# Two-layer network: attention, gated recurrence, product-key experts, second attention, gated MLP

A Trainium2 kernel in raw Bass, and a series of changes to it. Each change is traced through the code, then its result is given.

The kernel is written with explicit semaphores: the tensor engine fills two rings of three PSUM banks, `pa` (emptied by the scalar engine, `a_full`/`a_free`) and `pb` (emptied by the vector engine, `b_full`/`b_free`). `JOBS_A` and `JOBS_B` list the banks each job takes, and `ends` turns them into running totals, so a `b_free` wait for `B_END["o1"]` means that every bank through that job has been emptied. In the expert part the gpsimd engine copies 8 indices at a time into `iru` or `irv` and starts indirect DMAs into the rings `ur` and `vr_`, with credits on `u_free` and `v_free` and completion on `u_full[s]` and `v_full[s]`. On the vector engine `step` and `emptied` each make the engine wait for the instruction just issued. The Trainium skill's page "PSUM — Partial Sum Buffer" states that the VectorE queue is strict FIFO, so a landed increment of a later vector instruction also covers the vector instructions in front of it.

## The inputs

The reference program's inputs, by name, type and shape:

~~~text
x: float32 [1, 512, 1024]
meta_tokens: float32 [16, 1024]
mix_norm_w: float32 [1, 1024]
w_in: float32 [1, 1024, 3584]
rec_lb_logits: float32 [2, 512]
rec_norm_w: float32 [1, 4, 128]
diff_lambda_q1: float32 [1, 64]
diff_lambda_k1: float32 [1, 64]
diff_lambda_q2: float32 [1, 64]
diff_lambda_k2: float32 [1, 64]
diff_subln_w: float32 [1, 128]
w_out: float32 [1, 1024, 1024]
ffn_norm_w: float32 [1, 1024]
peer_w_query: float32 [1, 1024, 2048]
peer_subkeys: float32 [1, 8, 2, 128, 128]
peer_u: float32 [1, 16384, 1024]
peer_v: float32 [1, 16384, 1024]
final_norm_w: float32 [1024]
norm_g_2: float32 [1, 1024]
w_in_2: float32 [1, 1024, 5632]
sgu_ln_g_2: float32 [1, 8, 64]
sgu_ln_b_2: float32 [1, 8, 64]
w_spatial_2: float32 [1, 8, 128, 128]
b_spatial_2: float32 [1, 8, 128]
w_up_a_2: float32 [1, 512, 1024]
w_up_b_2: float32 [1, 512, 1024]
w_out_2: float32 [1, 1024, 1024]
final_norm_g_2: float32 [1024]
~~~

## The kernel

This version passes the check below. Parts that the changes do not touch are left out, as marked.

~~~python
from contextlib import ExitStack
import numpy as np
import concourse.bass as bass
from concourse import mybir
ALU = mybir.AluOpType
ACT = mybir.ActivationFunctionType
AXX = mybir.AxisListType.X
F32 = mybir.dt.float32
U32 = mybir.dt.uint32
I32 = mybir.dt.int32
P = 128
D = 1024
KT = D // P
SEQ = 512
NB = SEQ // P
NM = 16
T = NM + SEQ
W = 512
HA, DH = 4, 64
HR = 4
LEVELS = 7
HP = 8
NK = 128
TOP = 16
SLOTS = HP * TOP
RING = 8
H2, DH2 = 8, 64
NG, GC = 8, 64
EPS = 1e-6
NEG = -1e30
FMIN = -3.4028234663852886e38
LAM0 = 0.2
RA = RB = 3
CHUNKS = ["ak", "av", "rf", "ri", "aq", "rq", "rg", "o0", "o1", "p0", "p1", "p2", "p3",
          "q2", "k2", "v2", "za", "ub", "vb", "zb", "ga0", "ga1", "gb0", "gb1", "up0", "up1", "w0", "w1"]
WIN_AT = {"aq": 0, "ak": 1, "av": 2, "rq": 3, "rf": 4, "ri": 5, "rg": 6}
WIN2_AT = {n: i for i, n in enumerate(["q2", "k2", "v2", "za", "ub", "vb", "zb", "ga0", "ga1", "gb0", "gb1"])}
JOBS_A = [("ak", 5), ("av", 5), ("rf", 5), ("ri", 5), ("aq", 4), ("rq", 4), ("rg", 4)]
JOBS_B = [("trA", 10), ("rotk", 5), ("rotq", 4)]
for _b in range(NB):
    for _h in range(HA):
        JOBS_B.append((f"s{_b}{_h}", 4 if _b == NB - 1 else 2))
        JOBS_A.append((f"wt{_b}{_h}", 2 if _b == NB - 1 else 1))
        JOBS_A.append((f"o{_b}{_h}", 1))
JOBS_B += [(f"lv{l}", NB) for l in range(LEVELS + 1)]
JOBS_A += [("kdt", NB + 1)]
JOBS_B += [("st_m", 1)]
for _b in range(NB):
    JOBS_A += [(f"ro{_b}", 1)]
    JOBS_B += [(f"st{_b}", 1)] * (_b < NB - 1)
JOBS_B += [("mixt", 2 * NB), ("o0", NB), ("o1", NB)]
# ... lines 52 to 66 left out
def ends(jobs):
    at, out = 0, {}
    for name, n in jobs:
        at += n
        out[name] = at
    return out
A_END = ends(JOBS_A)
B_END = ends(JOBS_B)
class Arena:
    def __init__(self, tensor, at, end):
        self.tensor, self.at, self.end = tensor, at, end
    def take(self, n):
        ap = self.tensor[:, self.at:self.at + n]
        self.at += n
        assert self.at <= self.end, (self.at, self.end)
        return ap
def cut(ap, *dims):
    names = "abcd"[:len(dims)]
    return ap.rearrange(f"p ({' '.join(names)}) -> p {' '.join(names)}", **dict(zip(names, dims)))
def build(nc, t, out):
    ctx = ExitStack()
    with ctx:
        def sb(name, words, dt=F32):
            return ctx.enter_context(nc.sbuf_tensor(name, [P, words], dt))
        def sem(name):
            return ctx.enter_context(nc.semaphore(name))
        pa = [ctx.enter_context(nc.psum_tensor(f"pa{i}", [P, 512], F32)) for i in range(RA)]
        pb = [ctx.enter_context(nc.psum_tensor(f"pb{i}", [P, 512], F32)) for i in range(RB)]
        py = [ctx.enter_context(nc.psum_tensor(f"py{i}", [P, 512], F32)) for i in range(2)]
# ... lines 96 to 99 left out
        KB = 256
# ... lines 101 to 148 left out
        AT = cut(p1.take(NB * W), NB, W)
        o_rec = cut(p1.take(NB * W), NB, W)
        S = p1.take(W)
# ... lines 152 to 168 left out
        skT = cut(p2.take(2 * HP * NK), 2 * HP, NK)
        tk = Arena(area, word(_xnt), word(_xnt) + 8192)
        sc = cut(p2.take(NB * 2 * HP * NK), NB, 2 * HP, NK)
        ur = cut(p2.take(RING * D), RING, D)
        vr_ = cut(p2.take(RING * D), RING, D)
        ffnw = p2.take(D)
        dg = cut(p2.take(RING * P), RING, P)
        hid = cut(tk.take(2 * SLOTS), 2, SLOTS)
        idxu = cut(tk.take(2 * SLOTS).bitcast(I32), 2, SLOTS)
        iru = cut(p2.take(2 * RING).bitcast(I32), 2, RING)
        irv = cut(p2.take(2 * RING).bitcast(I32), 2, RING)
        d8 = p2.take(RING)
        dots = tk.take(SLOTS)
        gate = cut(tk.take(2 * SLOTS), 2, SLOTS)
        sv = cut(tk.take(2 * HP * TOP), 2 * HP, TOP)
        si = cut(tk.take(2 * HP * TOP).bitcast(U32), 2 * HP, TOP)
        sif = cut(tk.take(2 * HP * TOP), 2 * HP, TOP)
        s2 = tk.take(NK)
        cand = cut(tk.take(HP * TOP * TOP), HP, TOP, TOP)
        c2 = tk.take(TOP * TOP)
# ... lines 189 to 264 left out
        CP = 16 * 2
        CQ = 16 * 4
        @block.sync
        def _(sp):
# ... lines 269 to 275 left out
            for n, c in enumerate(CHUNKS):
                slot = wbuf[:, n % 2, :, :]
                if n >= 2:
# ... lines 279 to 281 left out
                    else:
                        sp.wait_ge(b_full, B_END[last])
                if c in WIN_AT:
                    src = [(0, t["w_in"][:, W * WIN_AT[c]:W * (WIN_AT[c] + 1)], slot)]
# ... lines 286 to 301 left out
                if c == "p0":
                    sp.wait_ge(b_free, B_END["o1"])
                    sp.dma_start(skT, t["skT"]).then_inc(ld_p, 16)
                    sp.dma_start(ffnw, t["ffnw"].broadcast_to([P, D])).then_inc(ld_p, 16)
# ... lines 306 to 318 left out
        def _(pe):
            na, nb, nw, wl = [0], [0], [0], [0, 0]
            def a_bank():
                n = na[0]
                if n >= RA:
                    pe.wait_ge(a_free, n - RA + 1)
                na[0] += 1
                return pa[n % RA]
            def b_bank():
                n = nb[0]
                if n >= RB:
                    pe.wait_ge(b_free, n - RB + 1)
                nb[0] += 1
                return pb[n % RB]
            def chunk(n_dma=1):
                n = nw[0]
                wl[n % 2] += 16 * n_dma
                pe.wait_ge(w_in_sem[n % 2], wl[n % 2])
                nw[0] += 1
                return wbuf[:, n % 2, :, :]
            def at(name_a=None, name_b=None):
                if name_a:
                    assert na[0] == A_END[name_a], (name_a, na[0], A_END[name_a])
                if name_b:
                    assert nb[0] == B_END[name_b], (name_b, nb[0], B_END[name_b])
            def mm(o, l, r, start, stop):
                return nc.tensor.matmul(o, l, r, start=start, stop=stop, skip_group_check=True)
            def cols_real(w, src, lo, bank):
                for i in range(4):
                    ps = bank()
                    for k in range(KT):
                        last = mm(ps[:, 0:SEQ], w[:, k, P * i:P * (i + 1)], src[:, k, lo:lo + SEQ], k == 0, k == KT - 1)
                    last.then_inc(a_full, 1)
                return last
            def cols_meta(w):
                ps = a_bank()
                for i in range(4):
                    for k in range(KT):
                        last = mm(ps[:, NM * i:NM * (i + 1)], w[:, k, P * i:P * (i + 1)], aT[:, k, 0:NM],
                                  k == 0, k == KT - 1)
                last.then_inc(a_full, 1)
                return last
            def rows_real(w, src, lo):
                for b in range(NB):
                    ps = a_bank()
                    for k in range(KT):
                        last = mm(ps[:, :], src[:, k, lo + P * b:lo + P * (b + 1)], w[:, k, :], k == 0, k == KT - 1)
                    last.then_inc(a_full, 1)
            def rows_meta(w):
                ps = a_bank()
                for k in range(KT):
                    last = mm(ps[0:NM, :], aT[:, k, 0:NM], w[:, k, :], k == 0, k == KT - 1)
                last.then_inc(a_full, 1)
            pe.wait_ge(ld_c, C1)
            for b in [4] + list(range(NB)):
                n = NM if b == 4 else P
                pe.wait_ge(rows_done, 1 if b == 4 else b + 2)
                for g in range(2):
                    ps = b_bank()
                    for k in range(4):
                        last = nc.tensor.transpose(ps[:, P * k:P * k + n], an[0:n, b, P * (4 * g + k):P * (4 * g + k + 1)],
                                                   ident[0:n, 0:n])
                    last.then_inc(b_full, 1)
            at(name_b="trA")
            pe.wait_ge(b_free, B_END["trA"])
            w = chunk()
            cols_real(w, aT, NM, a_bank)
# ... lines 386 to 390 left out
            for i in range(HA):
                mm(b_bank()[:, 0:SEQ], rotm, raw[:, i, NM:T], True, True).then_inc(b_full, 1)
            ps = b_bank()
            for i in range(HA):
                last = mm(ps[:, NM * i:NM * (i + 1)], rotm, raw[:, i, 0:NM], True, True)
            last.then_inc(b_full, 1)
            at("av", "rotk")
            w = chunk()
# ... lines 399 to 407 left out
            pe.wait_ge(a_free, A_END["aq"])
            for i in range(HA):
                mm(b_bank()[:, 0:SEQ], rotm, raw[:, i, NM:T], True, True).then_inc(b_full, 1)
            w = chunk()
            rows_real(w, aT, NM)
            at("rg", "rotq")
            pe.wait_ge(b_free, B_END["rotq"])
            pairs = [(b, hh) for b in range(NB) for hh in range(HA)]
            def scores(b, hh):
                lo = NM if b == NB - 1 else 0
                for part in range(2):
                    rows = slice(DH * part, DH * (part + 1))
                    mm(b_bank()[:, 0:NM + P * (b + 1) - lo], qT[rows, hh, P * b:P * (b + 1)],
                       kT[rows, hh, lo:NM + P * (b + 1)], True, True).then_inc(b_full, 1)
                for part in range(2 if lo else 0):
                    rows = slice(DH * part, DH * (part + 1))
                    mm(b_bank()[:, 0:NM], qT[rows, hh, P * b:P * (b + 1)], kT[rows, hh, 0:NM],
                       True, True).then_inc(b_full, 1)
            def sums(n, b, hh):
                pe.wait_ge(wt_ready, n + 1)
                ww = wts[:, n % 2, :]
                tiles = [ww[:, 0:P]] + [ww[:, NM + P * j:NM + P * (j + 1)] for j in range(b + 1)]
                for lo in range(0, len(tiles), 4):
                    ps = a_bank()
                    for j, x in enumerate(tiles[lo:lo + 4]):
                        last = nc.tensor.transpose(ps[:, P * j:P * (j + 1)], x, ident)
                    last.then_inc(a_full, 1)
                pe.wait_ge(a_free, A_END[f"wt{b}{hh}"])
                ps = a_bank()
                vcols = slice(P * hh, P * (hh + 1))
                mm(ps[:, 0:P], wT[0:NM, n % 2, 0:P], v[0:NM, 4, vcols], True, False)
                for j in range(b + 1):
                    last = mm(ps[:, 0:P], wT[:, n % 2, P * (j + 1):P * (j + 2)], v[:, j, vcols], False, j == b)
                last.then_inc(a_full, 1)
# ... lines 442 to 447 left out
            for l in range(LEVELS + 1):
                if l < LEVELS:
                    pe.wait_ge(x_ready, l + 1)
                for b in range(NB):
                    ps = b_bank()
                    for hh in range(HR):
# ... lines 454 to 456 left out
                        last = mm(ps[:, P * hh:P * (hh + 1)], left, right, True, True)
                    last.then_inc(b_full, 1)
            at(name_b=f"lv{LEVELS}")
            pe.wait_ge(kd_ready, 1)
# ... lines 461 to 468 left out
            for hh in range(HR):
                c = slice(P * hh, P * (hh + 1))
                last = mm(ps[:, c], kdT[0:NM, 4, c], vr[0:NM, 4, c], True, True)
            last.then_inc(b_full, 1)
            for b in range(NB):
                pe.wait_ge(s_ready, b + 1)
                pe.wait_ge(b_free, B_END[f"lv{LEVELS}"])
                ps = a_bank()
                for hh in range(HR):
# ... lines 478 to 484 left out
                for hh in range(HR):
                    c = slice(P * hh, P * (hh + 1))
                    last = mm(ps[:, c], kdT[:, b, c], vr[:, b, c], True, True)
                last.then_inc(b_full, 1)
            pe.wait_ge(mixrows, 2)
            for src in (o_att, o_rec):
                for b in range(NB):
                    ps = b_bank()
                    for k in range(4):
                        last = nc.tensor.transpose(ps[:, P * k:P * (k + 1)], src[:, b, P * k:P * (k + 1)], ident)
                    last.then_inc(b_full, 1)
            at("ro3", "mixt")
            pe.wait_ge(b_free, B_END["mixt"])
            for j in range(2):
                w = chunk()
                for b in range(NB):
                    ps = b_bank()
                    for k in range(KT):
                        last = mm(ps[:, :], mixT[:, k, P * b:P * (b + 1)], w[:, k, :], k == 0, k == KT - 1)
                    last.then_inc(b_full, 1)
            at(name_b="o1")
            for b in range(NB):
# ... lines 507 to 525 left out
            for b in range(NB):
# ... lines 527 to 530 left out
                with pe.Fori(0, SLOTS // RING) as it:
                    for s in range(RING):
                        if s % 4 == 0:
                            pe.wait_ge(dg_ready, it * 2 + (b * (SLOTS // 4) + s // 4 + 1))
                        pe.wait_ge(v_full[s], it * 16 + (b * (SLOTS // RING) * 16 + 16))
                        for c in range(2):
                            last = nc.tensor.matmul(py[c][:, :], dg[:, s, :], vr_[:, s, W * c:W * (c + 1)],
                                                    start=False, stop=False, skip_group_check=True)
                        last.then_inc(v_free, 1)
                for c in range(2):
                    last = mm(py[c][:, :], zero, h[:, b, W * c:W * (c + 1)], False, True)
                last.then_inc(y_full, 1)
            for b in range(NB):
                pe.wait_ge(rows_done, 5 + b + 1)
                for g in range(2):
                    ps = b_bank()
                    for k in range(4):
                        last = nc.tensor.transpose(ps[:, P * k:P * (k + 1)],
                                                   an2[:, b, P * (4 * g + k):P * (4 * g + k + 1)], ident)
                    last.then_inc(b_full, 1)
            pe.wait_ge(b_free, B_END["trH"])
            for c in CHUNKS[13:24]:
                w = chunk()
# ... lines 554 to 559 left out
            def scores2(b, hh):
                rows = slice(DH2 * (hh % 2), DH2 * (hh % 2 + 1))
                mm(b_bank()[:, 0:P * (b + 1)], q2T[rows, hh // 2, P * b:P * (b + 1)], k2T[rows, hh // 2, 0:P * (b + 1)],
                   True, True).then_inc(b_full, 1)
            scores2(*pairs2[0])
            for n, (b, hh) in enumerate(pairs2):
# ... lines 566 to 580 left out
            for b in range(NB):
                ps = b_bank()
                for g in range(NG):
                    last = mm(ps[:, GC * g:GC * (g + 1)], wsT[:, g, :], vb[:, b, GC * g:GC * (g + 1)], True, True)
                last.then_inc(b_full, 1)
            at(name_b="sgu")
            pe.wait_ge(y_ready, 2)
# ... lines 588 to 595 left out
            for j in range(2):
                w = chunk(2)
                for b in range(NB):
                    for half in range(2):
                        ps = b_bank()
                        for k in range(4):
                            last = mm(ps[:, :], yT[:, 4 * half + k, P * b:P * (b + 1)], w[:, 4 * half + k, :],
                                      k == 0, k == 3)
                        last.then_inc(b_full, 1)
            at(name_b="up1")
            pe.wait_ge(b_free, B_END["up1"])
            for b in range(NB):
                for g in range(2):
# ... lines 609 to 615 left out
            for j in range(2):
                w = chunk()
                for b in range(NB):
                    ps = b_bank()
                    for k in range(KT):
                        last = mm(ps[:, :], mT[:, k, P * b:P * (b + 1)], w[:, k, :], k == 0, k == KT - 1)
                    last.then_inc(b_full, 1)
            at(name_b="w1")
        @block.scalar
        def _(act):
            na, own = [0], [0]
            fn = nc.scalar.activation
            def bank():
                act.wait_ge(a_full, na[0] + 1)
                na[0] += 1
                return pa[(na[0] - 1) % RA]
            def step(ins):
                own[0] += 1
                ins.then_inc(act_s, 1)
                act.wait_ge(act_s, own[0])
            def empty(dst, func=ACT.Copy, cols=slice(0, 512), rows=slice(0, P), scale=1.0, view=None):
                ps = bank()[rows, cols]
                if view:
                    ps = view(ps)
                fn(dst, ps, func, scale=scale).then_inc(a_free, 1)
# ... lines 641 to 657 left out
            empty(raw[:, :, 0:NM], cols=slice(0, HA * NM), view=lambda x: cut(x, HA, NM))
            act.wait_ge(b_free, B_END["trA"])
            for b in range(NB):
                empty(v[:, b, :])
# ... lines 662 to 670 left out
            fn(gm, kmt[:, 0:HR * NM], ACT.Ln).then_inc(g_done, 1)
            act.wait_ge(b_free, B_END["rotk"])
            for i in range(HA):
                empty(raw[:, i, NM:T])
            for i in range(HR):
                empty(_qr[:, SEQ * i:SEQ * (i + 1)], ACT.Silu)
            for b in range(NB):
                empty(rg[:, b, :], ACT.Silu)
            act.wait_ge(b_free, B_END["rotq"])
            n = 0
            for b in range(NB):
# ... lines 682 to 710 left out
            for k in range(2):
                act.wait_ge(ms_done, 2 + k)
                fn(rt[:, 0:16], ss[:, 0:16], ACT.Sqrt).then_inc(rt_done, 1)
            act.wait_ge(b_free, B_END["o1"])
            for b in range(NB):
                last = fn(xn[:, b, :], h[:, b, :], ACT.Square, accum_out=ss[:, b:b + 1])
# ... lines 717 to 748 left out
            for b in range(NB):
                fn(an2[:, b, :], h[:, b, :], ACT.Copy, scale=rs[:, b:b + 1]).then_inc(rows_done, 1)
            act.wait_ge(b_free, B_END["trH"])
            for i in range(4):
                empty(q2T[:, i, :], scale=DH2 ** -0.5)
# ... lines 754 to 766 left out
            for b in range(NB):
                nk = P * (b + 1)
                for hh in range(H2):
# ... lines 770 to 774 left out
                    act.wait_ge(wl_ready, n + 1)
                    fn(e, zs[:, n % 2, 0:nk], ACT.Exp).then_inc(w_ready, 1)
                    empty(w2T[:, n % 2, 0:nk], cols=slice(0, nk))
                    empty(o2[:, b, DH2 * hh:DH2 * (hh + 1)], cols=slice(0, DH2))
# ... lines 779 to 782 left out
            for b in range(NB):
                for g in range(2):
                    empty(mT[:, 4 * g:4 * g + 4, P * b:P * (b + 1)], view=lambda x: cut(x, 4, P))
            act.wait_ge(b_free, B_END["w1"])
            for b in range(NB):
                last = fn(gb[:, b, :], h[:, b, :], ACT.Square, accum_out=ss[:, b:b + 1])
# ... lines 789 to 792 left out
        def _(dve):
            nb_, own = [0], [0]
            V = nc.vector
            def bank():
                dve.wait_ge(b_full, nb_[0] + 1)
                nb_[0] += 1
                return pb[(nb_[0] - 1) % RB]
            def emptied(ins):
                ins.then_inc(b_free, 1)
                dve.wait_ge(b_free, nb_[0])
            def step(ins):
                own[0] += 1
                ins.then_inc(dve_s, 1)
                dve.wait_ge(dve_s, own[0])
            def mean_root(k, n, count):
                V.tensor_scalar(ss[:, 0:n], ss[:, 0:n], 1.0 / count, EPS, ALU.mult, ALU.add).then_inc(ms_done, 1)
                dve.wait_ge(rt_done, k)
                V.reciprocal(rs[:, 0:n], rt[:, 0:n]).then_inc(rs_done, 1)
                dve.wait_ge(rs_done, k)
            def copy_level(l):
                for b in range(NB):
                    emptied(V.copy_predicated(cut(AT[:, b, :], HR, P),
                                              masks[:, l, :].bitcast(I32).unsqueeze(1).broadcast_to([P, HR, P]),
                                              cut(bank()[:, :], HR, P)))
# ... lines 817 to 840 left out
                for g in range(2):
                    ps = cut(bank()[:, :], 4, P)[:, :, 0:n]
                    emptied(V.tensor_tensor(aT[:, 4 * g:4 * g + 4, lo:lo + n], ps,
                                    normw[:, 4 * g:4 * g + 4].unsqueeze(2).broadcast_to([P, 4, n]), ALU.mult))
            dve.wait_ge(a_free, A_END["ak"])
            step(V.tensor_tensor(kT, raw, cosT.unsqueeze(1).broadcast_to([P, HA, T]), ALU.mult))
            for i in range(HA):
                ps = bank()
                step(V.tensor_tensor(St, ps[:, 0:SEQ], sinT[:, NM:T], ALU.mult))
                emptied(V.tensor_tensor(kT[:, i, NM:T], kT[:, i, NM:T], St, ALU.add))
            ps = cut(bank()[:, 0:HA * NM], HA, NM)
            step(V.tensor_tensor(cut(St[:, 0:HA * NM], HA, NM), ps, sinT[:, 0:NM].unsqueeze(1).broadcast_to([P, HA, NM]),
                                 ALU.mult))
            emptied(V.tensor_tensor(kT[:, :, 0:NM], kT[:, :, 0:NM], cut(St[:, 0:HA * NM], HA, NM), ALU.add))
            dve.wait_ge(a_free, A_END["rf"])
            for i in range(HR):
                for x in (_kr[:, SEQ * i:SEQ * (i + 1)], kmt[:, NM * i:NM * (i + 1)]):
                    last = V.tensor_scalar(x, x, olb[:, i:i + 1], lb[:, i:i + 1], ALU.mult, ALU.add)
            last.then_inc(f_raw, 1)
            dve.wait_ge(f_raw, 1)
            dve.wait_ge(g_done, 1)
            step(V.tensor_scalar(_kr, _kr, -1.0, 1.0, ALU.mult, ALU.add))
            step(V.tensor_scalar(kmt[:, 0:HR * NM], kmt[:, 0:HR * NM], -1.0, 1.0, ALU.mult, ALU.add))
# ... lines 864 to 875 left out
                step(V.tensor_tensor(St, ps[:, 0:SEQ], sinT[:, NM:T], ALU.mult))
                emptied(V.tensor_tensor(qT[:, i, :], qT[:, i, :], St, ALU.add))
            n = 0
            for b in range(NB):
                nk = NM + P * (b + 1)
                dl = NM + P * b
                for hh in range(HA):
                    if n:
                        dve.wait_ge(wt_ready, n)
                    lo = NM if b == NB - 1 else 0
                    for part in range(2):
                        ps = bank()
                        V.tensor_copy(es[:, part, lo:dl], ps[:, 0:dl - lo])
                        emptied(V.tensor_tensor(es[:, part, dl:nk], ps[:, dl - lo:nk - lo], tri, ALU.add))
                    for part in range(2 if lo else 0):
                        emptied(V.tensor_copy(es[:, part, 0:NM], bank()[:, 0:NM]))
                    step(V.tensor_reduce(mx[:, 0, :], es[:, :, 0:nk], AXX, ALU.max))
                    V.tensor_scalar(nm[:, 0, :], mx[:, 0, :], -(DH ** -0.5), None, ALU.mult).then_inc(mx_done, 1)
                    dve.wait_ge(e_done, n + 1)
                    step(V.reciprocal(rr[:, 0, :], rsum[:, 0, :]))
                    step(V.tensor_scalar(rr[:, 0, 1:2], rr[:, 0, 1:2], lam, -1.0, ALU.mult, ALU.mult))
                    if n >= 2:
                        dve.wait_ge(a_free, A_END[f"wt{(n - 2) // HA}{(n - 2) % HA}"])
                    step(V.tensor_scalar(es[:, 0, 0:nk], es[:, 0, 0:nk], rr[:, 0, 0:1], None, ALU.mult))
                    V.scalar_tensor_tensor(wts[:, n % 2, 0:nk], es[:, 1, 0:nk], rr[:, 0, 1:2], es[:, 0, 0:nk],
# ... lines 901 to 931 left out
            dve.wait_ge(kd_ready, 1)
            V.tensor_copy(S, bank()[:, :]).then_inc(s_ready, 1)
            dve.wait_ge(s_ready, 1)
            emptied(V.tensor_copy(St[:, 0:1], S[:, 0:1]))
            for b in range(NB - 1):
                ps = bank()
                dve.wait_ge(a_full, A_END[f"ro{b}"])
                elb = el[:, 0:16].rearrange("p (h b) -> p h b", b=NB)[:, :, b:b + 1].broadcast_to([P, HR, P])
                step(V.tensor_tensor(cut(S, HR, P), cut(S, HR, P), elb, ALU.mult))
                V.tensor_tensor(S, S, ps[:, :], ALU.add).then_inc(s_ready, 1)
                dve.wait_ge(s_ready, b + 2)
                emptied(V.tensor_copy(St[:, 1:2], ps[:, 0:1]))
            for k, (rows, end) in enumerate(((o_att, "o33"), (o_rec, "ro3"))):
                dve.wait_ge(a_free, A_END[end])
                flat = (o_att, o_rec)[k].rearrange("p b n -> p (b n)")
                step(V.tensor_tensor(cum, flat, flat, ALU.mult))
                step(V.tensor_reduce(ss[:, 0:16], cut(cum, 16, P), AXX, ALU.add))
                mean_root(2 + k, 16, P)
                if k == 0:
                    step(V.tensor_scalar(rs[:, 0:16], rs[:, 0:16], 1.0 - LAM0, None, ALU.mult))
                last = V.tensor_tensor(cut(flat, 16, P), cut(flat, 16, P), rs[:, 0:16].unsqueeze(2).broadcast_to([P, 16, P]),
                                       ALU.mult)
                if k == 1:
                    step(last)
                    last = V.tensor_tensor(o_rec, o_rec, rg, ALU.mult)
                last.then_inc(mixrows, 1)
                dve.wait_ge(mixrows, k + 1)
            for k in range(2):
                for b in range(NB):
                    ps = cut(bank()[:, :], 4, P)
                    wgt = recw.unsqueeze(2).broadcast_to([P, 4, P]) if k else sublnw.unsqueeze(2).broadcast_to([P, 4, P])
                    emptied(V.tensor_tensor(mixT[:, 4 * k:4 * k + 4, P * b:P * (b + 1)], ps, wgt, ALU.mult))
            for j in range(2):
                for b in range(NB):
                    emptied(V.tensor_tensor(h[:, b, W * j:W * (j + 1)], h[:, b, W * j:W * (j + 1)], bank()[:, :], ALU.add))
            dve.wait_ge(sq_done, 2)
            mean_root(4, NB, D)
            dve.wait_ge(ld_p, CP)
            for b in range(NB):
                V.scalar_tensor_tensor(xn[:, b, :], h[:, b, :], rs[:, b:b + 1], ffnw, ALU.mult, ALU.mult)\
                    .then_inc(xn_done, 1)
            dve.wait_ge(xn_done, NB)
            dve.wait_ge(a_free, A_END["sc3"])
            def topk(b):
# ... lines 976 to 1013 left out
                step(V.tensor_tensor(g3, g3, gsum[:, HP:2 * HP].unsqueeze(2).broadcast_to([P, HP, TOP]), ALU.mult))
            V.memset(zero, 0.0).then_inc(v_free, RING)
            V.memset(d8, 0.0).then_inc(u_free, RING)
            dve.wait_ge(u_free, RING)
            for stage in range(NB + 1):
                if stage < NB:
                    topk(stage)
                bb, bv = stage, stage - 1
                with dve.Fori(0, SLOTS // RING) as it:
                    if stage < NB:
                        for s in range(RING):
                            dve.wait_ge(u_full[s], it * 16 + (bb * (SLOTS // RING) * 16 + 16))
                            V.tensor_tensor_reduce(ur[:, s, :], ur[:, s, :], xn[:, bb, :], 1.0, 0.0, ALU.mult, ALU.add,
                                                   d8[:, s:s + 1]).then_inc(u_free, 1)
                        dve.wait_ge(u_free, it * RING + (RING + bb * SLOTS + RING))
                        V.tensor_copy(dots[:, bass.ds(it * RING, RING)], d8).then_inc(fv, 1)
                        dve.wait_ge(fv, it + (bb * (SLOTS // RING) + 1))
                    if stage:
                        for half in range(2):
                            dve.wait_ge(v_free, it * RING + (bv * SLOTS + 4 * half + 4))
                            V.tensor_tensor(dg[:, 4 * half:4 * half + 4, :], ident.unsqueeze(1).broadcast_to([P, 4, P]),
                                            hid[:, bv % 2, bass.ds(it * RING + 4 * half, 4)].unsqueeze(2)
                                            .broadcast_to([P, 4, P]), ALU.mult).then_inc(dg_ready, 1)
                if stage < NB:
                    dve.wait_ge(fv, (bb + 1) * (SLOTS // RING))
                    V.memset(d8, 0.0).then_inc(dots_ready, 1)
                    dve.wait_ge(hid_ready, bb + 1)
                    step(V.tensor_tensor(hid[:, bb % 2, :], dots, gate[:, bb % 2, :], ALU.mult))
                if stage:
                    dve.wait_ge(y_full, stage)
                    for c in range(2):
                        last = V.tensor_copy(h[:, bv, W * c:W * (c + 1)], py[c][:, :])
# ... lines 1046 to 1048 left out
            dve.wait_ge(ld_p, CP + 16)
            for b in range(NB):
                last = V.scalar_tensor_tensor(h[:, b, :], h[:, b, :], rs[:, b:b + 1], finw1, ALU.mult, ALU.mult)
            last.then_inc(h1_done, 1)
            dve.wait_ge(sq_done, 4)
            mean_root(6, NB, D)
            for b in range(NB):
                for g in range(2):
                    ps = cut(bank()[:, :], 4, P)
                    emptied(V.tensor_tensor(hT[:, 4 * g:4 * g + 4, P * b:P * (b + 1)], ps,
                                    normg2[:, 4 * g:4 * g + 4].unsqueeze(2).broadcast_to([P, 4, P]), ALU.mult))
            dve.wait_ge(ld_q, CQ)
            dve.wait_ge(a_free, A_END["vb"])
            vflat = vb.rearrange("p b n -> p (b n)")
            NGB = NB * NG
            v3 = cut(vflat, NGB, GC)
            V.memset(wsT[GC:P, :, 0:GC], 0.0)
            step(V.tensor_reduce(gst[:, 0, :], v3, AXX, ALU.add))
            step(V.tensor_scalar(gst[:, 0, :], gst[:, 0, :], 1.0 / GC, None, ALU.mult))
            step(V.tensor_tensor(cut(vc, NGB, GC), v3, gst[:, 0, :].unsqueeze(2).broadcast_to([P, NGB, GC]), ALU.subtract))
# ... lines 1069 to 1075 left out
            step(V.tensor_tensor(cut(vc, NB, W), cut(vc, NB, W), lng.unsqueeze(1).broadcast_to([P, NB, W]), ALU.mult))
            V.tensor_tensor(vb, cut(vc, NB, W), lnb.unsqueeze(1).broadcast_to([P, NB, W]), ALU.add).then_inc(ln_v, 1)
            step(V.memset(ones, 1.0))
            n = 0
            for b in range(NB):
                nk = P * (b + 1)
                for hh in range(H2):
                    if n >= 2:
                        dve.wait_ge(w_ready, n - 1)
                    z = zs[:, n % 2, :]
                    ps = bank()
                    if b:
                        V.tensor_copy(z[:, 0:P * b], ps[:, 0:P * b])
                    emptied(V.tensor_tensor(z[:, P * b:nk], ps[:, P * b:nk], stri, ALU.add))
                    V.tensor_copy(sp_[:, n % 2, 0:1], z[:, 0:1]).then_inc(zs_ready, 1)
                    dve.wait_ge(l_ready, n + 1)
                    step(V.scalar_tensor_tensor(sp_[:, n % 2, 0:nk], z[:, 0:nk], 0.0, ae[:, n % 2, 0:nk], ALU.max, ALU.add))
                    rc = sp_[:, n % 2, 0:nk]
                    step(V.tensor_tensor_scan(rcs[:, 0:nk][:, ::-1], ones[:, 0:nk], rc[:, ::-1], 0.0, ALU.mult, ALU.add))
                    V.tensor_tensor(z[:, 0:nk], z[:, 0:nk], rcs[:, 0:nk], ALU.subtract).then_inc(wl_ready, 1)
                    n += 1
            dve.wait_ge(a_free, A_END["o237"])
            for b in range(NB):
# ... lines 1099 to 1118 left out
                V.scalar_tensor_tensor(h[:, b, :], h[:, b, :], rs[:, b:b + 1], finw, ALU.mult, ALU.mult)\
                    .then_inc(fin_ready, 1)
        @block.gpsimd
        def _(pool):
            steps = 0
            for stage in range(NB + 1):
                bu, bv = stage, stage - 1
                if stage < NB:
                    pool.wait_ge(idx_ready, stage + 1)
                per = (stage < NB) + (stage > 0)
                with pool.Fori(0, SLOTS // (2 * RING)) as it:
                    for turn in range(2):
                        at = it * (2 * RING) + turn * RING
                        if stage < NB:
                            nc.gpsimd.tensor_copy(iru[:, turn, :], idxu[:, bu % 2, bass.ds(at, RING)]).then_inc(pool_s, 1)
                        if stage:
                            nc.gpsimd.tensor_copy(irv[:, turn, :], idxu[:, bv % 2, bass.ds(at, RING)]).then_inc(pool_s, 1)
                        pool.wait_ge(pool_s, it * (2 * per) + (steps + per * (turn + 1)))
                        nc.gpsimd.nop(nofuse=True)
                        for s in range(RING):
                            if stage < NB:
                                pool.wait_ge(u_free, it * (2 * RING) + (bu * SLOTS + turn * RING + s + 1))
                                nc.gpsimd.nop(nofuse=True)
                                nc.gpsimd.indirect_dma_start(ur[:, s, :], None, t["peer_u"], bass.IndirectOffsetOnAxis(
                                    ap=iru[:, turn, s:s + 1].bitcast(U32), axis=0)).then_inc(u_full[s], 16)
                            if stage:
                                pool.wait_ge(v_free, it * (2 * RING) + (bv * SLOTS + turn * RING + s + 1))
                                nc.gpsimd.nop(nofuse=True)
                                nc.gpsimd.indirect_dma_start(vr_[:, s, :], None, t["peer_v"], bass.IndirectOffsetOnAxis(
                                    ap=irv[:, turn, s:s + 1].bitcast(U32), axis=0)).then_inc(v_full[s], 16)
                steps += (SLOTS // RING) * per
def word(ap):
    return ap.offset
def shape_constants():
    d = 2 * (np.arange(DH // 2, dtype=np.float32))
    inv = (np.float32(10000.0) ** (-d / np.float32(DH))).astype(np.float32)
    ang = np.arange(T, dtype=np.float32)[:, None] * inv[None, :]
    ang = np.concatenate([ang, ang], axis=-1)
    cos, sin = np.cos(ang).T.astype(np.float32), np.sin(ang).T.astype(np.float32)
    rot = np.zeros((P, P), np.float32)
    half = DH // 2
    for part in range(2):
        for i in range(half):
            rot[DH * part + half + i, DH * part + i] = -1.0
            rot[DH * part + i, DH * part + half + i] = 1.0
    s, q = np.arange(P)[:, None], np.arange(P)[None, :]
    masks = []
    for l in range(LEVELS):
        hf = (P // 2) >> l
        masks.append((s // (2 * hf) == q // (2 * hf)) & (s % (2 * hf) < hf) & (q % (2 * hf) >= hf))
    masks.append(s == q)
    return {
        "ident": np.eye(P, dtype=np.float32),
        "cosT": np.concatenate([cos, cos], 0), "sinT": np.concatenate([sin, sin], 0), "rotm": rot,
        "masks": np.ascontiguousarray(np.stack(masks, 1).astype(np.int32)),
        "tri": np.where(q <= s, 0.0, NEG).astype(np.float32),
        "stri": np.where(q < s, 0.0, NEG).astype(np.float32),
        "iota": np.ascontiguousarray(np.broadcast_to(np.arange(TOP, dtype=np.float32), (P, TOP))),
    }
def kernel(**inputs):
# ... lines 1179 to 1202 left out
    for name, a in arrays.items():
        a = c(a)
        feed[f"in_{name}"] = a
        t[name] = nc.dram_tensor(f"in_{name}", a.shape, mybir.dt.from_np(a.dtype), kind="ExternalInput").ap()
    out = nc.dram_tensor("out_0", (SEQ, D), F32, kind="ExternalOutput").ap()
# ... lines 1208 to 1211 left out
~~~

## The check

Each version is built for the chip and then run in the instruction-level simulator with its race detector on. The run must end, and the outputs must be finite and agree with the reference within bounds. A version can fail by a data race (a PSUM bank conflict among them), a semaphore race, a deadlock, NaN or inf, wrong values, a read of memory that it has not written, or a refusal by the build. The simulator fills memory that was never written with NaN and refuses most reads of bytes that still belong to an earlier tile.

## Change 1, to the kernel above

~~~diff
--- before.py
+++ after.py
@@ -175,8 +175,8 @@
         dg = cut(p2.take(RING * P), RING, P)
         hid = cut(tk.take(2 * SLOTS), 2, SLOTS)
         idxu = cut(tk.take(2 * SLOTS).bitcast(I32), 2, SLOTS)
-        iru = cut(p2.take(2 * RING).bitcast(I32), 2, RING)
-        irv = cut(p2.take(2 * RING).bitcast(I32), 2, RING)
+        iru = p2.take(RING).bitcast(I32)
+        irv = p2.take(RING).bitcast(I32)
         d8 = p2.take(RING)
         dots = tk.take(SLOTS)
         gate = cut(tk.take(2 * SLOTS), 2, SLOTS)
@@ -1125,28 +1125,26 @@
                 bu, bv = stage, stage - 1
                 if stage < NB:
                     pool.wait_ge(idx_ready, stage + 1)
-                per = (stage < NB) + (stage > 0)
-                with pool.Fori(0, SLOTS // (2 * RING)) as it:
-                    for turn in range(2):
-                        at = it * (2 * RING) + turn * RING
+                with pool.Fori(0, SLOTS // RING) as it:
+                    if stage < NB:
+                        nc.gpsimd.tensor_copy(iru, idxu[:, bu % 2, bass.ds(it * RING, RING)]).then_inc(pool_s, 1)
+                    if stage:
+                        nc.gpsimd.tensor_copy(irv, idxu[:, bv % 2, bass.ds(it * RING, RING)]).then_inc(pool_s, 1)
+                    per = (stage < NB) + (stage > 0)
+                    pool.wait_ge(pool_s, it * per + (steps + per))
+                    nc.gpsimd.nop(nofuse=True)
+                    for s in range(RING):
                         if stage < NB:
-                            nc.gpsimd.tensor_copy(iru[:, turn, :], idxu[:, bu % 2, bass.ds(at, RING)]).then_inc(pool_s, 1)
+                            pool.wait_ge(u_free, it * RING + (bu * SLOTS + s + 1))
+                            nc.gpsimd.nop(nofuse=True)
+                            nc.gpsimd.indirect_dma_start(ur[:, s, :], None, t["peer_u"], bass.IndirectOffsetOnAxis(
+                                ap=iru[:, s:s + 1].bitcast(U32), axis=0)).then_inc(u_full[s], 16)
                         if stage:
-                            nc.gpsimd.tensor_copy(irv[:, turn, :], idxu[:, bv % 2, bass.ds(at, RING)]).then_inc(pool_s, 1)
-                        pool.wait_ge(pool_s, it * (2 * per) + (steps + per * (turn + 1)))
-                        nc.gpsimd.nop(nofuse=True)
-                        for s in range(RING):
-                            if stage < NB:
-                                pool.wait_ge(u_free, it * (2 * RING) + (bu * SLOTS + turn * RING + s + 1))
-                                nc.gpsimd.nop(nofuse=True)
-                                nc.gpsimd.indirect_dma_start(ur[:, s, :], None, t["peer_u"], bass.IndirectOffsetOnAxis(
-                                    ap=iru[:, turn, s:s + 1].bitcast(U32), axis=0)).then_inc(u_full[s], 16)
-                            if stage:
-                                pool.wait_ge(v_free, it * (2 * RING) + (bv * SLOTS + turn * RING + s + 1))
-                                nc.gpsimd.nop(nofuse=True)
-                                nc.gpsimd.indirect_dma_start(vr_[:, s, :], None, t["peer_v"], bass.IndirectOffsetOnAxis(
-                                    ap=irv[:, turn, s:s + 1].bitcast(U32), axis=0)).then_inc(v_full[s], 16)
-                steps += (SLOTS // RING) * per
+                            pool.wait_ge(v_free, it * RING + (bv * SLOTS + s + 1))
+                            nc.gpsimd.nop(nofuse=True)
+                            nc.gpsimd.indirect_dma_start(vr_[:, s, :], None, t["peer_v"], bass.IndirectOffsetOnAxis(
+                                ap=irv[:, s:s + 1].bitcast(U32), axis=0)).then_inc(v_full[s], 16)
+                steps += (SLOTS // RING) * ((stage < NB) + (stage > 0))
 def word(ap):
     return ap.offset
 def shape_constants():
~~~

The index buffers `iru` and `irv` shrink from two alternating rows of `RING` words to one row each, and the gpsimd loop now handles `RING` slots per iteration instead of two turns of `RING`. Two things are to be checked: whether the `pool_s`, `u_free` and `v_free` thresholds match the new iteration step, and whether every indirect DMA has read its indices before the next `tensor_copy` overwrites `iru` or `irv`.

The loop makes 16 trips of 8 slots. Each trip issues `per` copies, and the `pool_s` wait asks for `it * per + (steps + per)`, their running total. The two memsets give `u_free` and `v_free` 8 credits each, and every consumed slot adds one, so `it * RING` plus the stage offset plus `s + 1` asks that slot `s` of the trip before was consumed. The thresholds match the new step.

In stage 0, trip 0 fills the 8 words of `iru` and starts 8 gathers, each reading one `iru[:, s:s + 1]` and reporting completion on `u_full[s]`. Their `u_free` waits ask for 1 to 8, which `V.memset(d8, 0.0)` alone satisfies, so passing them does not prove that any gather has finished.

Trip 1 opens with the `tensor_copy` into `iru`, with no further wait in front of it. It can overwrite an index that the gather into `ur[:, 0, :]` has yet to read. `irv` has the same gap, but its first use is stage 1, so `iru` is met first.

Verdict: it fails with a data race.

Result: the version failed with a data race.

~~~text
RaceCondition: Single-core race (core 0)
WRITE(area) without proper synchronization with prior op READ(area) that updates u_full0 to 16, but this WRITE only waited on u_full0 >= 0.
Prior Instruction I-6294 :  PL DMACopy out=[dt.float32@area_set+20480:[[39700, 128], [1, 1024]]] in=[dt.float32@in_peer_u_set:[[1024, 16384], [1, 1024]], dt.uint32@area_set+38912:[[39700, 128], [1, 1]], R[Pool_last_index_6292]] queue=qPoolDynamic mode=Copy oob_is_err=True cce_op=AluOpType.bypass single_packet=False ant_dge_precooked=False  update:S[u_full0]+=16
Current Instruction I-6275 :  PL TensorCopy out=[dt.int32@area_set+38912:[[39700, 128], [1, 8]]] in=[dt.int32@area_set:R[Pool_tmp_6282][[39700, 128], [1, 8]]]  update:S[pool_s]++1
~~~

## Change 2, to the kernel above

~~~diff
--- before.py
+++ after.py
@@ -940,7 +940,7 @@
                 step(V.tensor_tensor(cut(S, HR, P), cut(S, HR, P), elb, ALU.mult))
                 V.tensor_tensor(S, S, ps[:, :], ALU.add).then_inc(s_ready, 1)
                 dve.wait_ge(s_ready, b + 2)
-                emptied(V.tensor_copy(St[:, 1:2], ps[:, 0:1]))
+                V.tensor_copy(St[:, 1:2], ps[:, 0:1]).then_inc(b_free, 1)
             for k, (rows, end) in enumerate(((o_att, "o33"), (o_rec, "ro3"))):
                 dve.wait_ge(a_free, A_END[end])
                 flat = (o_att, o_rec)[k].rearrange("p b n -> p (b n)")
@@ -960,10 +960,11 @@
                 for b in range(NB):
                     ps = cut(bank()[:, :], 4, P)
                     wgt = recw.unsqueeze(2).broadcast_to([P, 4, P]) if k else sublnw.unsqueeze(2).broadcast_to([P, 4, P])
-                    emptied(V.tensor_tensor(mixT[:, 4 * k:4 * k + 4, P * b:P * (b + 1)], ps, wgt, ALU.mult))
+                    V.tensor_tensor(mixT[:, 4 * k:4 * k + 4, P * b:P * (b + 1)], ps, wgt, ALU.mult).then_inc(b_free, 1)
             for j in range(2):
                 for b in range(NB):
-                    emptied(V.tensor_tensor(h[:, b, W * j:W * (j + 1)], h[:, b, W * j:W * (j + 1)], bank()[:, :], ALU.add))
+                    V.tensor_tensor(h[:, b, W * j:W * (j + 1)], h[:, b, W * j:W * (j + 1)], bank()[:, :], ALU.add)\
+                        .then_inc(b_free, 1)
             dve.wait_ge(sq_done, 2)
             mean_root(4, NB, D)
             dve.wait_ge(ld_p, CP)
@@ -1055,8 +1056,9 @@
             for b in range(NB):
                 for g in range(2):
                     ps = cut(bank()[:, :], 4, P)
-                    emptied(V.tensor_tensor(hT[:, 4 * g:4 * g + 4, P * b:P * (b + 1)], ps,
-                                    normg2[:, 4 * g:4 * g + 4].unsqueeze(2).broadcast_to([P, 4, P]), ALU.mult))
+                    V.tensor_tensor(hT[:, 4 * g:4 * g + 4, P * b:P * (b + 1)], ps,
+                                    normg2[:, 4 * g:4 * g + 4].unsqueeze(2).broadcast_to([P, 4, P]), ALU.mult)\
+                        .then_inc(b_free, 1)
             dve.wait_ge(ld_q, CQ)
             dve.wait_ge(a_free, A_END["vb"])
             vflat = vb.rearrange("p b n -> p (b n)")
~~~

Four vector-engine evacuations, covering `St[:, 1:2]`, `mixT`, `h` and `hT`, still increment `b_free` but no longer make the vector engine wait for that increment. Two things are to be checked: whether every later access to `mixT`, `h` and `hT` is ordered behind its writer by some remaining wait, and whether successive writes to `St[:, 1:2]` stay ordered through the `s_ready` waits.

`ends` gives `B_END["mixt"]` = 103 and `B_END["o1"]` = 111, and each bank still yields one `b_free` increment. `pe.wait_ge(b_free, B_END["mixt"])` needs all 8 `mixT` increments before `mixT` is read. The 8 adds into `h` touch disjoint blocks. `act.wait_ge(b_free, B_END["o1"])` holds back the squares of `h`, and on the vector engine `mean_root(4, NB, D)` ends in a wait on `rs_done` for a reciprocal queued behind the adds, so the FIFO queue has finished them before `xn` is formed. The 8 blocks of `hT` are disjoint, and the `CHUNKS[13:24]` loop starts only behind `pe.wait_ge(b_free, B_END["trH"])`. These readers are ordered.

`St[:, 1:2]` is written in `NB - 1` = 3 trips. Between two of these copies stands the add with `.then_inc(s_ready, 1)`, followed by `dve.wait_ge(s_ready, b + 2)`, for 2, 3 and 4 after the initial 1. That add is queued behind the previous trip's copy, so its increment shows the copy complete before the next one is issued. The writes stay ordered.

Verdict: it passes the check.

Result: the version passed the check.

## Change 3, to the kernel above

~~~diff
--- before.py
+++ after.py
@@ -1055,8 +1055,9 @@
             for b in range(NB):
                 for g in range(2):
                     ps = cut(bank()[:, :], 4, P)
-                    emptied(V.tensor_tensor(hT[:, 4 * g:4 * g + 4, P * b:P * (b + 1)], ps,
-                                    normg2[:, 4 * g:4 * g + 4].unsqueeze(2).broadcast_to([P, 4, P]), ALU.mult))
+                    V.tensor_tensor(hT[:, 4 * g:4 * g + 4, P * b:P * (b + 1)], ps,
+                                    normg2[:, 4 * g:4 * g + 4].unsqueeze(2).broadcast_to([P, 4, P]), ALU.mult)\
+                        .then_inc(b_free, 1)
             dve.wait_ge(ld_q, CQ)
             dve.wait_ge(a_free, A_END["vb"])
             vflat = vb.rearrange("p b n -> p (b n)")
@@ -1086,7 +1087,8 @@
                     ps = bank()
                     if b:
                         V.tensor_copy(z[:, 0:P * b], ps[:, 0:P * b])
-                    emptied(V.tensor_tensor(z[:, P * b:nk], ps[:, P * b:nk], stri, ALU.add))
+                    V.tensor_tensor(z[:, P * b:nk], ps[:, P * b:nk], stri, ALU.add).then_inc(b_free, 1)
+                    dve.wait_ge(b_free, nb_[0])
                     V.tensor_copy(sp_[:, n % 2, 0:1], z[:, 0:1]).then_inc(zs_ready, 1)
                     dve.wait_ge(l_ready, n + 1)
                     step(V.scalar_tensor_tensor(sp_[:, n % 2, 0:nk], z[:, 0:nk], 0.0, ae[:, n % 2, 0:nk], ALU.max, ALU.add))
~~~

The `hT` evacuation now increments `b_free` without a vector-engine wait, and the `emptied` call that finishes `z` is written out as its increment and its wait. Two things are to be checked: whether the tensor engine's `b_free` wait for `B_END["trH"]` covers every write of `hT` before it is read, and whether the copy of `z[:, 0:1]` into `sp_` still follows the completed add into `z`.

The tensor engine fills one bank for each of the `NB` × 2 = 8 pairs `(b, g)`, and the vector engine answers each with one write of `hT[:, 4 * g:4 * g + 4, P * b:P * (b + 1)]`. The eight blocks are disjoint, so these writes need no order among themselves. Each carries its bank's `b_free` increment. `pe.wait_ge(b_free, B_END["trH"])` follows that loop directly, so no later `pb` bank is filled that could supply a missing count. The wait passes only with all eight writes done, and the `CHUNKS[13:24]` loop comes after it.

`emptied` consists of `ins.then_inc(b_free, 1)` and `dve.wait_ge(b_free, nb_[0])`, the same two operations as the new lines. `bank()` has already counted `ps` in `nb_[0]`, so the wait includes this add's own increment. For `b` = 0 the add writes `z[:, 0:1]`. For larger `b` that column comes from `V.tensor_copy(z[:, 0:P * b], ps[:, 0:P * b])`, queued in front of the add in the FIFO queue. The increment covers both, so the copy into `sp_` reads finished values.

Verdict: it passes the check.

Result: the version passed the check.

## Change 4, to the kernel above

~~~diff
--- before.py
+++ after.py
@@ -39,7 +39,7 @@
 JOBS_B = [("trA", 10), ("rotk", 5), ("rotq", 4)]
 for _b in range(NB):
     for _h in range(HA):
-        JOBS_B.append((f"s{_b}{_h}", 4 if _b == NB - 1 else 2))
+        JOBS_B.append((f"s{_b}{_h}", 3))
         JOBS_A.append((f"wt{_b}{_h}", 2 if _b == NB - 1 else 1))
         JOBS_A.append((f"o{_b}{_h}", 1))
 JOBS_B += [(f"lv{l}", NB) for l in range(LEVELS + 1)]
@@ -175,8 +175,8 @@
         dg = cut(p2.take(RING * P), RING, P)
         hid = cut(tk.take(2 * SLOTS), 2, SLOTS)
         idxu = cut(tk.take(2 * SLOTS).bitcast(I32), 2, SLOTS)
-        iru = cut(p2.take(2 * RING).bitcast(I32), 2, RING)
-        irv = cut(p2.take(2 * RING).bitcast(I32), 2, RING)
+        iru = p2.take(RING).bitcast(I32)
+        irv = p2.take(RING).bitcast(I32)
         d8 = p2.take(RING)
         dots = tk.take(SLOTS)
         gate = cut(tk.take(2 * SLOTS), 2, SLOTS)
@@ -414,15 +414,16 @@
             pe.wait_ge(b_free, B_END["rotq"])
             pairs = [(b, hh) for b in range(NB) for hh in range(HA)]
             def scores(b, hh):
-                lo = NM if b == NB - 1 else 0
                 for part in range(2):
                     rows = slice(DH * part, DH * (part + 1))
-                    mm(b_bank()[:, 0:NM + P * (b + 1) - lo], qT[rows, hh, P * b:P * (b + 1)],
-                       kT[rows, hh, lo:NM + P * (b + 1)], True, True).then_inc(b_full, 1)
-                for part in range(2 if lo else 0):
+                    mm(b_bank()[:, 0:P * (b + 1)], qT[rows, hh, P * b:P * (b + 1)], kT[rows, hh, NM:NM + P * (b + 1)],
+                       True, True).then_inc(b_full, 1)
+                ps = b_bank()
+                for part in range(2):
                     rows = slice(DH * part, DH * (part + 1))
-                    mm(b_bank()[:, 0:NM], qT[rows, hh, P * b:P * (b + 1)], kT[rows, hh, 0:NM],
-                       True, True).then_inc(b_full, 1)
+                    last = mm(ps[:, NM * part:NM * (part + 1)], qT[rows, hh, P * b:P * (b + 1)], kT[rows, hh, 0:NM],
+                              True, True)
+                last.then_inc(b_full, 1)
             def sums(n, b, hh):
                 pe.wait_ge(wt_ready, n + 1)
                 ww = wts[:, n % 2, :]
@@ -882,13 +883,13 @@
                 for hh in range(HA):
                     if n:
                         dve.wait_ge(wt_ready, n)
-                    lo = NM if b == NB - 1 else 0
                     for part in range(2):
                         ps = bank()
-                        V.tensor_copy(es[:, part, lo:dl], ps[:, 0:dl - lo])
-                        emptied(V.tensor_tensor(es[:, part, dl:nk], ps[:, dl - lo:nk - lo], tri, ALU.add))
-                    for part in range(2 if lo else 0):
-                        emptied(V.tensor_copy(es[:, part, 0:NM], bank()[:, 0:NM]))
+                        if b:
+                            V.tensor_copy(es[:, part, NM:dl], ps[:, 0:P * b])
+                        emptied(V.tensor_tensor(es[:, part, dl:nk], ps[:, P * b:P * (b + 1)], tri, ALU.add))
+                    ps = cut(bank()[:, 0:2 * NM], 2, NM)
+                    emptied(V.tensor_copy(es[:, :, 0:NM], ps))
                     step(V.tensor_reduce(mx[:, 0, :], es[:, :, 0:nk], AXX, ALU.max))
                     V.tensor_scalar(nm[:, 0, :], mx[:, 0, :], -(DH ** -0.5), None, ALU.mult).then_inc(mx_done, 1)
                     dve.wait_ge(e_done, n + 1)
@@ -1125,28 +1126,26 @@
                 bu, bv = stage, stage - 1
                 if stage < NB:
                     pool.wait_ge(idx_ready, stage + 1)
-                per = (stage < NB) + (stage > 0)
-                with pool.Fori(0, SLOTS // (2 * RING)) as it:
-                    for turn in range(2):
-                        at = it * (2 * RING) + turn * RING
+                with pool.Fori(0, SLOTS // RING) as it:
+                    if stage < NB:
+                        nc.gpsimd.tensor_copy(iru, idxu[:, bu % 2, bass.ds(it * RING, RING)]).then_inc(pool_s, 1)
+                    if stage:
+                        nc.gpsimd.tensor_copy(irv, idxu[:, bv % 2, bass.ds(it * RING, RING)]).then_inc(pool_s, 1)
+                    per = (stage < NB) + (stage > 0)
+                    pool.wait_ge(pool_s, it * per + (steps + per))
+                    nc.gpsimd.nop(nofuse=True)
+                    for s in range(RING):
                         if stage < NB:
-                            nc.gpsimd.tensor_copy(iru[:, turn, :], idxu[:, bu % 2, bass.ds(at, RING)]).then_inc(pool_s, 1)
+                            pool.wait_ge(u_free, it * RING + (bu * SLOTS + s + 1))
+                            nc.gpsimd.nop(nofuse=True)
+                            nc.gpsimd.indirect_dma_start(ur[:, s, :], None, t["peer_u"], bass.IndirectOffsetOnAxis(
+                                ap=iru[:, s:s + 1].bitcast(U32), axis=0)).then_inc(u_full[s], 16)
                         if stage:
-                            nc.gpsimd.tensor_copy(irv[:, turn, :], idxu[:, bv % 2, bass.ds(at, RING)]).then_inc(pool_s, 1)
-                        pool.wait_ge(pool_s, it * (2 * per) + (steps + per * (turn + 1)))
-                        nc.gpsimd.nop(nofuse=True)
-                        for s in range(RING):
-                            if stage < NB:
-                                pool.wait_ge(u_free, it * (2 * RING) + (bu * SLOTS + turn * RING + s + 1))
-                                nc.gpsimd.nop(nofuse=True)
-                                nc.gpsimd.indirect_dma_start(ur[:, s, :], None, t["peer_u"], bass.IndirectOffsetOnAxis(
-                                    ap=iru[:, turn, s:s + 1].bitcast(U32), axis=0)).then_inc(u_full[s], 16)
-                            if stage:
-                                pool.wait_ge(v_free, it * (2 * RING) + (bv * SLOTS + turn * RING + s + 1))
-                                nc.gpsimd.nop(nofuse=True)
-                                nc.gpsimd.indirect_dma_start(vr_[:, s, :], None, t["peer_v"], bass.IndirectOffsetOnAxis(
-                                    ap=irv[:, turn, s:s + 1].bitcast(U32), axis=0)).then_inc(v_full[s], 16)
-                steps += (SLOTS // RING) * per
+                            pool.wait_ge(v_free, it * RING + (bv * SLOTS + s + 1))
+                            nc.gpsimd.nop(nofuse=True)
+                            nc.gpsimd.indirect_dma_start(vr_[:, s, :], None, t["peer_v"], bass.IndirectOffsetOnAxis(
+                                ap=irv[:, s:s + 1].bitcast(U32), axis=0)).then_inc(v_full[s], 16)
+                steps += (SLOTS // RING) * ((stage < NB) + (stage > 0))
 def word(ap):
     return ap.offset
 def shape_constants():
~~~

Each attention score pair now uses three `pb` banks, with both parts' `NM` meta columns sharing one, and the gpsimd loop uses single-row `iru` and `irv` with `RING` slots per iteration. Two things are to be checked: whether bank order, columns and `B_END` counts agree between `scores` and the evacuation into `es`, and whether indirect DMAs have read `iru` and `irv` before the next `tensor_copy` rewrites them.

Each pair takes three banks in `scores`, `JOBS_B` lists 3, and the evacuation calls `bank()` once per part and once more. A part's columns go to `es[:, part, NM:nk]`, and columns 0 to 31 of the third bank split into two runs of 16 for `es[:, :, 0:NM]`. Order, columns and counts agree.

How the third bank is filled decides. Its two matmuls write all 128 partitions of one `ps`, 16 columns each. `rows` is 0:64 for part 0 and 64:128 for part 1, so the two use different row tiles, and no wait stands between them. The Trainium skill's page "PSUM — Partial Sum Buffer" says that such writes into one bank and quadrant collide, with an error from 4 columns upward. The first pair already does this.

`iru` is faulty as well: trip 0's `u_free` waits ask for 1 to 8, all supplied by `V.memset(d8, 0.0)`, so trip 1's `tensor_copy` can rewrite indices still being read. The gathers come after this attention, so the bank collision is met first.

Verdict: it fails with a data race.

Result: the version failed with a data race.

~~~text
PsumBankConflict: PSUM bank conflict (core 0): PE WRITE(pb0) and the earlier PE WRITE(pb0) both use PSUM bank 3, partitions 0-31, and nothing orders them: the earlier instruction is PE instruction #359 and engine PE is only synchronized with PE instructions through #332. PSUM collision: two Tensor Engine matmuls from different row tiles (stationary operands at SBUF partitions 0 and 64, tiling mode 64x128) write the same PSUM bank quadrant (partitions 0-127 and 0-127) without ordering. The PE array runs different row tiles of one tiling mode concurrently; on trn2 this is NRT error 1004 (PSUM_COLLISION) at 4 or more fp32 columns per matmul and silently wrong sums at 1-2 columns. Order the two with a semaphore wait, or put them on different banks. (neuron-cc's scheduler fences such pairs, in a pass concourse does not run; Tile serializes the accesses to each PSUM bank.)
[cut]
~~~

## Change 5, to the kernel above

~~~diff
--- before.py
+++ after.py
@@ -847,11 +847,11 @@
             for i in range(HA):
                 ps = bank()
                 step(V.tensor_tensor(St, ps[:, 0:SEQ], sinT[:, NM:T], ALU.mult))
-                emptied(V.tensor_tensor(kT[:, i, NM:T], kT[:, i, NM:T], St, ALU.add))
+                V.tensor_tensor(kT[:, i, NM:T], kT[:, i, NM:T], St, ALU.add).then_inc(b_free, 1)
             ps = cut(bank()[:, 0:HA * NM], HA, NM)
             step(V.tensor_tensor(cut(St[:, 0:HA * NM], HA, NM), ps, sinT[:, 0:NM].unsqueeze(1).broadcast_to([P, HA, NM]),
                                  ALU.mult))
-            emptied(V.tensor_tensor(kT[:, :, 0:NM], kT[:, :, 0:NM], cut(St[:, 0:HA * NM], HA, NM), ALU.add))
+            V.tensor_tensor(kT[:, :, 0:NM], kT[:, :, 0:NM], cut(St[:, 0:HA * NM], HA, NM), ALU.add).then_inc(b_free, 1)
             dve.wait_ge(a_free, A_END["rf"])
             for i in range(HR):
                 for x in (_kr[:, SEQ * i:SEQ * (i + 1)], kmt[:, NM * i:NM * (i + 1)]):
~~~

In the key rotation, the adds of `St` into `kT`, for both real and meta columns, now increment `b_free` without the vector engine waiting for it. Two things are to be checked: whether each add has finished reading `St` before the next multiply overwrites it, and whether all of `kT` is written before `scores` reads it behind the `b_free` wait for `B_END["rotq"]`.

Per head, a multiply writes `St` under `step`, and an add then reads `St` into `kT`. At `i` = 0 the `step` wait stands before the add, so it covers the multiply only. Next come `bank()` and the `i` = 1 multiply, which writes the same 512 columns of `St`. The `b_full` wait in `bank()` does not help: the tensor engine fills that bank, index 11, behind waits for `b_free` of 10 (`B_END["trA"]`) and, in `b_bank`, of 9, while this add brings increment 11.

The queue places the multiply behind the add, but the Trainium skill's page "VectorE: DVE Perf Modes" calls the flush between vector ops no data-visibility fence and lets an op that is not held start earlier. Nothing waits for the add's read of `St`. The multiplies for `i` = 2, 3 and the meta columns repeat this; `i` = 1 is met first.

`B_END["rotq"]` is 10 + 5 + 4 = 19, and the five `kT` adds supply five of those increments, so `pe.wait_ge(b_free, B_END["rotq"])` does cover `kT`. The overwrite of `St` remains a data race.

Verdict: it fails with a data race.

Result: the version failed with a data race.

~~~text
RaceCondition: Single-core race (core 0)
WRITE(area) without proper synchronization with prior op READ(area) which is DVE instruction #32, but this WRITE is only synchronized with DVE instructions through #31.
Prior Instruction I-3720 : DVE TensorTensor wait:S[dve_s]>=16 out=[dt.float32@area_set+9360:[[39700, 128], [1, 512]]] in=[dt.float32@area_set+9360:[[39700, 128], [1, 512]], dt.float32@area_set+33328:[[39700, 128], [1, 512]]] op=AluOpType.add  update:S[b_free]++1
Current Instruction I-3722 : DVE TensorTensor wait:S[b_full]>=12 out=[dt.float32@area_set+33328:[[39700, 128], [1, 512]]] in=[dt.float32@pb2_set:[[512, 128], [1, 512]], dt.float32@area_set+35408:[[39700, 128], [1, 512]]] op=AluOpType.mult  update:S[dve_s]++1
~~~
